# A change to a kernel

A Trainium2 kernel in raw Bass. Each change is traced through the code before it is run; then its result is given, and at the end why.

## The inputs

From the reference program:

~~~python
D_MODEL = 1024
BATCH = 1
SEQ = 256
DEPTH = 2
GRID_W = 64
CTX_LEN = 256
CHUNK = 64
GLA_HEADS = 4
GLA_DK = 64
GLA_DV = 128
GLA_GATE_RANK = 16
GLA_GATE_TAU = 16.0
ATT_Q_HEADS = 8
ATT_KV_HEADS = 2
ATT_HEAD_DIM = 64
ATT_GROUP = ATT_Q_HEADS // ATT_KV_HEADS
ROPE_AXIS_DIM = ATT_HEAD_DIM // 2
ROPE_THETA = 10000.0
Q_BLOCK = 128
HGRN_HEADS = 8
HGRN_DF = 128
HGRN_DV = D_MODEL // HGRN_HEADS
D_FF = ((8 * D_MODEL + 3 * 256 - 1) // (3 * 256)) * 256
EVEN_SIZES = (GLA_HEADS * GLA_DK, GLA_HEADS * GLA_DK, GLA_HEADS * GLA_DV, GLA_HEADS * GLA_DV, 2 * GLA_GATE_RANK,
              ATT_Q_HEADS * ATT_HEAD_DIM, ATT_KV_HEADS * ATT_HEAD_DIM, ATT_KV_HEADS * ATT_HEAD_DIM)
ODD_SIZES = (HGRN_HEADS * HGRN_DF,) * 3 + (HGRN_HEADS * HGRN_DV,) * 2
EVEN_MIX = GLA_HEADS * GLA_DV + ATT_Q_HEADS * ATT_HEAD_DIM
ODD_MIX = HGRN_HEADS * HGRN_DV
N_EVEN = (DEPTH + 1) // 2
N_ODD = DEPTH // 2
EPS = 1e-6
ADA_CHUNKS = 6
H_A = 8
Q_LORA = 256
KV_LORA = 128
NOPE_DIM = 64
def setup_inputs(seed=0):
    out = dict(first_inputs(seed))
    for name, value in second_inputs(seed + 1).items():
        if name != "x":
            out[name + "_2"] = value
    return out
def setup_inputs(seed=0):
    import zlib
    import numpy as np
    out = dict(_drawn_inputs(seed))
    spreads = {}
    factors = {'norm_post_mix': 3.748,
     'norm_pre_ffn': 3.39,
     'norm_post_ffn': 4.23,
     'gla_b_gate': 8.0,
     'gla_out_norm': 5.585,
     'att_q_norm': 8.0,
     'att_k_norm': 8.0,
     'hgrn_lower_bounds': 8.0,
     'hgrn_out_norm': 6.597,
     'norm1_g_2': 8.0,
     'norm2_g_2': 6.705,
     'mla_q_norm_g_2': 8.0,
     'mla_w_uq_2': 4.082,
     'mla_kv_norm_g_2': 8.0,
     'mla_qn_g_2': 8.0,
     'mla_kn_g_2': 8.0,
     's5_a_re_f_2': 64.0,
     's5_a_im_f_2': 59.496,
     's5_b_re_f_2': 64.0,
     's5_b_im_f_2': 64.0,
     's5_c_re_f_2': 64.0,
     's5_c_im_f_2': 64.0,
     's5_log_dt_f_2': 64.0,
     's5_a_re_b_2': 64.0,
     's5_a_im_b_2': 59.832,
     's5_b_re_b_2': 64.0,
     's5_b_im_b_2': 64.0,
     's5_c_re_b_2': 64.0,
     's5_c_im_b_2': 64.0,
     's5_log_dt_b_2': 64.0}
    for name, (base, spread) in spreads.items():
        noise = np.random.default_rng([zlib.crc32(name.encode()), seed]).standard_normal(out[name].shape)
        drawn = base * np.exp(spread * noise) if base else spread * noise
        out[name] = jnp.asarray(drawn.astype(out[name].dtype))
    for name, factor in factors.items():
        out[name] = (out[name] * factor).astype(out[name].dtype)
    return out
~~~

## The kernel

This version passes the check below. Parts that the changes do not touch are left out, as marked.

~~~python
from contextlib import ExitStack
import itertools
import math
import numpy as np
import concourse.bass as bass
from concourse import mybir
F32 = mybir.dt.float32
F32R = mybir.dt.float32r
U8 = mybir.dt.uint8
ALU = mybir.AluOpType
ACT = mybir.ActivationFunctionType
AX = mybir.AxisListType
D = 1024
KT = 8
T = 512
TC = 256
# ... lines 17 to 22 left out
    at = 0
# ... lines 24 to 39 left out
    at = 0
# ... lines 41 to 47 left out
    early, at = at, stay
# ... lines 49 to 59 left out
    def then_inc(self, sem, step):
        return self
# ... lines 62 to 65 left out
        self.sems, self.n, self.at, self.bank, self.ends = {}, {}, {}, {}, {}
# ... lines 67 to 80 left out
    def __init__(self, p, name, e, core=None, stage="start"):
        self.p, self.E, self.name, self.e, self.stage = p, p.E, name, e, stage
        self.core = {"seen": {}, "table": None, "turn": {}, "free": {}, "frees": {}} if core is None else core
        self.kind = stage.split(".")[-1]
        self.own = None
    def on(self, stage):
        return type(self)(self.p, self.name, self.e, self.core, stage)
    def sig(self, *key, bank=None):
        name = f"{self.kind}_{self.name}"
        n = self.E.up(name, (self.stage,) + key if key else None, 1)
        self.own = (name, n)
        if self.E.counting:
            self.E.ends[self.stage, self.name] = (name, n)
        if bank is not None:
            self.E.bank[(self.stage,) + key] = bank
        return self.E.sem(name), 1
# ... lines 97 to 104 left out
        return self.p.ps[self.E.bank[key]] if key in self.E.bank else None
# ... lines 106 to 111 left out
        for (stage, _), (name, n) in list(self.E.ends.items()):
# ... lines 113 to 117 left out
class Pe(Engine):
    def mm(self, out, w, x, start, stop):
        if self.e is None:
            return BLANK
        return self.e.matmul(out, w, x, start=start, stop=stop, skip_group_check=True)
    def mm3(self, out, w, x, start, stop):
        for n, (i, j) in enumerate(((0, 1), (0, 0), (1, 0))):
            ins = self.mm(out, w[i], x[j], start and n == 0, stop and n == 2)
        return ins
    def tr(self, out, a):
        if self.e is None:
            return BLANK
        return self.e.transpose(out, a, self.p.c("ident"))
    def take(self, lo=0, hi=8):
        i = lo + self.core["turn"].get((lo, hi), 0) % (hi - lo)
        self.core["turn"][lo, hi] = self.core["turn"].get((lo, hi), 0) + 1
        self.vacant(i)
        return i, self.p.ps[i]
    def vacant(self, i):
        if i in self.core["free"]:
            stage, key = self.core["free"][i]
            self.wait_ge(*key, of=stage)
    def until(self, i, *key):
        self.core["free"][i] = (self.stage, key)
class Vec(Engine):
    def tt(self, out, a, b, op):
        return BLANK if self.e is None else self.e.tensor_tensor(out, a, b, op)
    def mul(self, out, a, b):
        return self.tt(out, a, b, ALU.mult)
# ... lines 147 to 150 left out
    def ts(self, out, a, s1, op0, s2=None, op1=None):
# ... lines 152 to 155 left out
        return BLANK if self.e is None else self.e.scalar_tensor_tensor(out=out, in0=a, scalar=s, in1=b, op0=op0, op1=op1)
# ... lines 157 to 175 left out
    def act(self, out, a, func, scale=1.0, bias=0.0, accum=None):
        self.table(func)
        if self.e is None:
            return BLANK
        if accum is None:
            return self.e.activation(out, a, func, bias=bias, scale=scale)
        return self.e.activation(out, a, func, bias=bias, scale=scale, accum_out=accum)
    def copy(self, out, a, scale=None):
        if self.e is None:
            return BLANK
        return self.e.activation(out, a, ACT.Copy) if scale is None else self.e.activation(out, a, ACT.Copy, scale=scale)
# ... lines 187 to 195 left out
        for stage, key in self.core["frees"].get(i, ()):
# ... lines 197 to 207 left out
class Program:
    def __init__(self, nc, ctx, io):
        self.nc, self.ctx, self.io = nc, ctx, io
        self.E = Events(nc, ctx)
        sb = lambda n, shape, dt=F32: ctx.enter_context(nc.sbuf_tensor("sb_" + n, shape, dt))
# ... lines 213 to 215 left out
        self.X = sb("X", [128, KT, T])
# ... lines 217 to 221 left out
        self.RS = sb("RS", [128, T])
# ... lines 223 to 234 left out
        self.PS = ctx.enter_context(nc.psum_tensor("ps", [128, 8, 512], F32))
        self.ps = [self.PS[:, i, :] for i in range(8)]
# ... lines 237 to 241 left out
        a, _ = VEC[name]
# ... lines 243 to 246 left out
    def eps(self, rows=128):
        return self.v("eps")[0:rows, 0:1]
# ... lines 249 to 266 left out
    def __init__(self, room, at=0, end=None):
        self.room, self.at, self.end = room, at, end
# ... lines 269 to 280 left out
        a, _ = VEC["c"]
# ... lines 282 to 287 left out
    def act(self, act):
        act = act.on(self.name)
        act.wait_ge("vec")
        act.act(self.e, self.src, ACT.Exp, scale=-1.0).then_inc(*act.sig("exp"))
# ... lines 292 to 306 left out
class Mods:
    def __init__(self, p, n, W, bias, blk, l, pre, post, pre2, post2, pause, bufs, more_bufs=None, kn=2):
# ... lines 309 to 311 left out
        self.bias = VEC[bias][0] + 48 * l
        self.M, self.CO = p.MM[n % 2], p.COS[n % 2]
        self.loads = 3 * self.nq
        self.at = [bufs[g % len(bufs)] if g < 4 or more_bufs is None else more_bufs[g % len(more_bufs)] for g in range(self.loads)]
# ... lines 316 to 371 left out
    def act(self, act, parts=(0, 1, 2)):
        for r in parts:
            for _ in range((self.nq - 1) * (1 + self.pause) + 1):
                yield
            self.copy_act(act, r)
            for _ in range(self.pause):
                yield
            yield
            yield
            yield
    def cols_dve(self, dve, r):
# ... lines 383 to 388 left out
        i.then_inc(*e.sig("cols"))
        e.wait_ge()
        for j, (part, idx, name, one) in enumerate(self.rows):
# ... lines 392 to 406 left out
class Norm:
    def __init__(self, p, stage, n0, j, shift, mods, x=None, context=None, two=False):
        self.p, self.stage, self.n0, self.j, self.shift, self.mods = p, stage, n0, j, shift, mods
        self.x, self.bank = x, 6 if x is None else 0 if x[0] != "odd.res" else 3
        self.context, self.two = context, two
        self.s0 = n0 if context is None else TC
        self.first = p.room(11264, T)
    def coeffs(self, t, w):
        return self.mods.CO[:, self.j, w, t:t + 1], self.mods.M[:, 8 * self.shift + t, w:w + 1]
    def pe(self, pe):
        p, a = self.p, self.s0
        pe.vacant(self.bank)
        for t in range(1, KT, 2) if self.two else range(KT):
            pe.wait_ge("two" if self.two else "sq", t)
# ... lines 421 to 424 left out
    def pool(self, pool):
        if self.two:
            for t in range(1, KT, 2):
                pool.wait_ge("sq", t)
                a, b = self.p.H[:, t - 1, self.n0:T], self.p.H[:, t, self.n0:T]
                pool.add(a, a, b).then_inc(*pool.sig("two", t))
    def context_act(self, act):
        p, act = self.p, act.on(self.stage)
        act.wait_ge(*self.context[1:], of=self.context[0])
        for t in range(KT):
            act.act(p.H[:, t, 0:TC], p.X[:, t, 0:TC], ACT.Square).then_inc(*act.sig("csq", t))
            yield
    def context_pe(self, pe, ps):
        pe = pe.on(self.stage)
        for t in range(KT):
            pe.wait_ge("csq", t)
            i = pe.mm(ps[:, TC:T], self.p.c("ones"), self.p.H[:, t, 0:TC], t == 0, t == KT - 1)
        i.then_inc(*pe.sig("csum"))
    def context_root(self, act, ps):
        p, act = self.p, act.on(self.stage)
        act.wait_ge("csum")
        act.act(p.RS[:, 0:TC], ps[:, TC:T], ACT.Ln, scale=1.0 / D, bias=p.eps()).then_inc(*act.sig("clnsum"))
        act.wait_ge("clnsum")
        act.act(p.RS[:, 0:TC], p.RS[:, 0:TC], ACT.Exp, scale=-0.5).then_inc(*act.sig("crstd"))
    def head_act(self, act, meanwhile=None):
        p, a, rs = self.p, self.s0, self.p.RS[:, self.s0 - self.n0:T - self.n0]
        for t in range(KT):
            if self.x is not None:
                act.wait_ge(*self.x[1:], t, of=self.x[0])
            act.act(p.H[:, t, a:T], p.X[:, t, a:T], ACT.Square).then_inc(*act.sig("sq", t))
        if meanwhile is not None:
            meanwhile(act)
        act.wait_ge("sumsq")
        act.act(rs, p.ps[self.bank][:, 0:T - a], ACT.Ln, scale=1.0 / D, bias=p.eps()).then_inc(*act.sig("lnsum"))
        act.wait_ge()
        act.act(rs, rs, ACT.Exp, scale=-0.5).then_inc(*act.sig("rstd"))
    def act_shift(self, act, t):
        p, n0 = self.p, self.n0
        act.wait_ge("xn", t)
        for w, a, b in halves(n0):
            sc, sh = self.coeffs(t, w)
            i = act.act(p.H[:, t, a:b], p.H[:, t, a:b], ACT.Identity, scale=sc, bias=sh)
        i.then_inc(*act.sig("h", t))
# ... lines 468 to 478 left out
    def dve_one(self, dve, t):
        p, n0, n = self.p, self.n0, T - self.n0
        dve.mul(p.H[:, t, n0:T], p.X[:, t, n0:T], p.RS[:, 0:n]).then_inc(*dve.sig("xn", t))
    def dve_shift(self, dve, t):
        p, n0 = self.p, self.n0
        self.mods.wait_co(dve, self.j)
        dve.wait_ge("xn", t)
# ... lines 486 to 493 left out
    def act_part(self, act, k):
        p, n0, n = self.p, self.n0, T - self.n0
        act.wait_ge("h", k)
        act.copy(p.HP[:, 0, k, 0:n], p.H[:, k, n0:T]).then_inc(*act.sig("hi", k))
    def dve_part(self, dve, k):
# ... lines 499 to 501 left out
        dve.sub(p.HP[:, 1, k, 0:n], p.H[:, k, n0:T], p.HP[:, 0, k, 0:n].bitcast(F32)).then_inc(*dve.sig("hp", k))
    def flow_act(self, act, pieces):
# ... lines 504 to 506 left out
        for t in range(KT):
            if t == 0:
                act.wait_ge("xn", 0)
# ... lines 510 to 519 left out
    def flow_dve(self, dve, pieces):
# ... lines 521 to 523 left out
        for t in range(KT):
            if t == 0:
                dve.mul(self.first[:, 0:T - n0], p.X[:, 0, n0:T], p.RS[:, 0:T - n0]).then_inc(*dve.sig("xn", 0))
                self.mods.wait_co(dve, self.j)
                dve.wait_ge("xn", 0)
                for w, a, b in halves(n0):
                    sc, sh = self.coeffs(0, w)
                    i = dve.ts(p.H[:, 0, a:b], self.first[:, a - n0:b - n0], sc, ALU.mult, sh, ALU.add)
# ... lines 532 to 540 left out
            if t == 4:
                pieces.norm_dve(dve, 2)
        self.dve_part(dve, KT - 1)
class ByFour(Norm):
    @staticmethod
    def turned(x):
        return x.rearrange("p (n s) -> p s n", s=4)
    def part(self, t, w):
        return self.p.H[:, t, :].rearrange("p (s g n) -> p s g n", s=4, g=2)[:, :, 1 - w]
    def dve_one(self, dve, t):
        p = self.p
        h = p.H[:, t, :].rearrange("p (s n) -> p s n", s=4)
        dve.mul(h, self.turned(p.X[:, t, :]), self.turned(p.RS[:, :])).then_inc(*dve.sig("xn", t))
    def act_shift(self, act, t):
        act.wait_ge("xn", t)
        for w in range(2):
            sc, sh = self.coeffs(t, w)
            h = self.part(t, w)
            i = act.act(h, h, ACT.Identity, scale=sc, bias=sh)
        i.then_inc(*act.sig("h", t))
    def dve_shift(self, dve, t):
        self.mods.wait_co(dve, self.j)
        dve.wait_ge("xn", t)
        for w in range(2):
            sc, sh = self.coeffs(t, w)
            h = self.part(t, w)
            i = dve.ts(h, h, sc, ALU.mult, sh, ALU.add)
        i.then_inc(*dve.sig("h", t))
class Resid:
# ... lines 570 to 572 left out
        self.bank = 0 if down.banks is None else 4
        self.late = 6 if n0 == 0 else 8
        self.context = None
    def pe(self, pe):
        p, n, pe = self.p, T - self.n0, pe.on(self.name)
        banks = self.down.banks
# ... lines 579 to 611 left out
    def act(self, act):
        p, n0, n, act = self.p, self.n0, T - self.n0, act.on(self.name)
        for t in range(KT):
            if self.down.add:
                act.wait_ge("y", t)
            else:
                act.wait_ge("sum", self.down.c, t, of=self.src)
            act.act(self.sq[:, t, 0:n], self.src_of(t), ACT.Square).then_inc(*act.sig("sq", t))
        for t in range(4, self.late):
            self.gate_act(act, t)
        act.wait_ge("sumsq")
        rs = p.RS[:, n0:T]
        act.act(rs, p.ps[self.bank][:, 0:n], ACT.Ln, scale=1.0 / D, bias=p.eps()).then_inc(*act.sig("lnsum"))
        act.wait_ge("lnsum")
        act.act(rs, rs, ACT.Exp, scale=-0.5).then_inc(*act.sig("rstd"))
        for t in range(self.late, KT):
            self.gate_act(act, t)
        if self.context is not None:
            self.context.context_root(act, p.ps[self.bank])
    def add_up(self, dve, t):
        n = T - self.n0
        first = [g[0] for g in self.groups if t in g][0]
# ... lines 634 to 662 left out
class Pieces:
# ... lines 664 to 667 left out
        for n, (size, _) in enumerate(loads):
            self.list += [(n, c, c + 1024 >= size) for c in range(0, size, 1024)]
        self.last = [max(x for x, piece in enumerate(self.list) if piece[0] == n) for n in range(len(loads))]
# ... lines 671 to 682 left out
    def act_part(self, act, x):
        if x < len(self.list):
            n, c, _ = self.list[x]
            act.wait_ge("load", n)
            if x >= 4:
                act.wait_ge("used", x - 4)
            elif self.prior is not None:
                act.wait_ge("used", max(y for y in range(len(self.prior.list)) if y % 4 == x), of=self.prior.name)
# ... lines 691 to 723 left out
def down_loads(W, k0, k1):
    def load(a, kn):
        view = lambda s: s[:, 0:kn * D].rearrange("p (k n) -> p k n", k=kn)
        return kn * D, [(view, W[128 * a:128 * (a + kn), :].rearrange("(k p) n -> p k n", p=128))]
# ... lines 728 to 733 left out
def four_pe(p, pe, pieces, x, n, u, cols):
    bs = []
    for k in range(KT):
        if k % 2 == 0:
            y = next(pieces)
            pe.wait_ge("w", y)
            w = p.wp(y % 4)
        pe.wait_ge("hp", k)
        for a in range(4):
            if k == 0:
                bs.append(pe.take())
            b, ps = bs[a]
            c = cols(a, k) % 1024
            i = pe.mm3(ps[:, 0:n], [z[:, c:c + 128] for z in w], x(k), k == 0, k == KT - 1)
            if k == KT - 1:
                i.then_inc(*pe.sig("out", u, a, bank=b))
                pe.until(b, "taken", u, a)
        if k % 2 == 1:
            if k < KT - 1:
                i.then_inc(*pe.sig("used", y))
            else:
                pe.E.at[pe.stage, "used", y] = pe.E.at[pe.stage, "out", u, 3]
def tokens4_pe(p, pe, pieces, u, small=None):
    bs = []
    for k in range(KT):
        if k == 2 and small is not None:
            small.turn_pe(pe)
        if k % 2 == 0:
            y = next(pieces)
            pe.wait_ge("w", y)
            w = p.wp(y % 4)
        c = 512 * (k % 2)
        pe.wait_ge("hp", k)
        for a in range(4):
            if k == 0:
                bs.append(pe.take())
            b, ps = bs[a]
            i = pe.mm3(ps[:, :], [p.HP[:, z, k, 128 * a:128 * a + 128] for z in range(2)], [z[:, c:c + 512] for z in w], k == 0, k == KT - 1)
            if k == KT - 1:
                i.then_inc(*pe.sig("out", u, a, bank=b))
                pe.until(b, "taken", u, a)
        if k % 2 == 1:
            if k < KT - 1:
                i.then_inc(*pe.sig("used", y))
            else:
                pe.E.at[pe.stage, "used", y] = pe.E.at[pe.stage, "out", u, 3]
def narrow_pe(p, pe, pieces, u, blocks):
    bs = []
    for k in range(KT):
        if k % 2 == 0:
            y = next(pieces)
            pe.wait_ge("w", y)
            w = p.wp(y % 4)
        pe.wait_ge("hp", k)
        for a, (kind, c0, m, at, _) in enumerate(blocks):
            if k == 0:
                bs.append(pe.take())
            b, ps = bs[a]
            cut = [z[:, 512 * (k % 2) + c0:512 * (k % 2) + c0 + m] for z in w]
            if kind == "tokens":
                i = pe.mm3(ps[:, 0:m], [p.HP[:, z, k, 128 * at:128 * at + 128] for z in range(2)], cut, k == 0, k == KT - 1)
# ... lines 795 to 799 left out
        if k % 2 == 1:
            if k < KT - 1:
                i.then_inc(*pe.sig("used", y))
            else:
                pe.E.at[pe.stage, "used", y] = pe.E.at[pe.stage, "out", u, len(blocks) - 1]
class Small:
# ... lines 806 to 808 left out
    def pe(self, e, pieces):
        p, u = self.p, self.u
        (b0, ps0), (b1, ps1), (b2, ps2) = (e.take() for _ in range(3))
        for k in range(KT):
# ... lines 813 to 823 left out
            if k % 2 == 1:
                if k < KT - 1:
                    i.then_inc(*e.sig("used", y))
# ... lines 827 to 834 left out
    def turn_pe(self, e):
        p = self.p
        e.wait_ge("taken", self.u, 1)
        b, ps = e.take()
        for j in range(4):
            i = e.tr(ps[:, 128 * j:128 * j + 128], self.wide[:, 128 * j:128 * j + 128])
        i.then_inc(*e.sig("turned", bank=b))
        e.until(b, "values")
    def act(self, e):
        u = self.u
        ps = e.wait_ge("out", u, 0)
        for g in range(2):
            for h in range(2):
                i = e.copy(self.keys[64 * h:64 * h + 64, g, :], ps[64 * g:64 * g + 64, :])
        i.then_inc(*e.sig("taken", u, 0))
        ps = e.wait_ge("out", u, 1)
        e.copy(self.wide, ps[:, :]).then_inc(*e.sig("taken", u, 1))
        ps = e.wait_ge("out", u, 2)
        e.copy(self.z, ps[:, :]).then_inc(*e.sig("taken", u, 2))
    def turned_act(self, e):
        ps = e.wait_ge("turned")
        e.copy(self.values.rearrange("p j x -> p (j x)"), ps[:, :]).then_inc(*e.sig("values"))
class Down:
    def __init__(self, p, c, kt, n, x, bufs, Y, add=False, last=False, resid=None, banks=None):
        self.p, self.c, self.kt, self.n, self.x, self.bufs, self.Y, self.add, self.last, self.resid = p, c, kt, n, x, bufs, Y, add, last, resid
        self.banks = banks
    def at(self, t):
        if self.banks is None:
            return self.p.ps[t][:, 0:self.n]
        return self.p.ps[self.banks[t // 2]][:, 256 * (t % 2):256 * (t % 2) + self.n]
    def row_pe(self, pe, k, y, ts=tuple(range(KT))):
        p, c, last = self.p, self.c, k == self.kt - 1
        pe.wait_ge("w", y)
        pe.wait_ge("xp", c, k)
        w = p.wp(y % 4)
        for t in ts:
            at, x, first = self.at(t), self.bufs[k % len(self.bufs)], k == 0
            if first and self.banks is None:
                pe.vacant(t)
            elif first and t % 2 == 0:
                pe.vacant(self.banks[t // 2])
                at, x = p.ps[self.banks[t // 2]], p.hp(k, T)
            i = pe.mm3(at, [z[:, 128 * t:128 * t + 128] for z in w], x, first and (self.banks is None or t % 2 == 0), last)
            if last and self.banks is None:
                i.then_inc(*pe.sig("sum", c, t, bank=t))
                pe.until(t, "y", c, t)
            elif last and t % 2 == 1:
                i.then_inc(*pe.sig("sum", c, t))
                pe.E.at[pe.stage, "sum", c, t - 1] = pe.E.at[pe.stage, "sum", c, t]
        if last:
            pe.E.at[pe.stage, "used", y] = pe.E.at[pe.stage, "xused", c, k] = pe.E.at[pe.stage, "sum", c, KT - 1]
        else:
            i.then_inc(*pe.sig("used", y))
            pe.E.at[pe.stage, "xused", c, k] = pe.E.at[pe.stage, "used", y]
    def pe(self, pe, pieces):
        for k in range(self.kt):
            self.row_pe(pe, k, next(pieces))
    def act_part(self, act, k, ready):
        if k < self.kt:
            nb = len(self.bufs)
            ready(act, k)
            if k >= nb:
                act.wait_ge("xused", self.c, k - nb)
            elif self.c:
                act.wait_ge("sum", self.c - 1, KT - 1)
            act.copy(self.bufs[k % nb][0], self.x(k)).then_inc(*act.sig("xhi", self.c, k))
# ... lines 901 to 903 left out
    def act(self, act, ahead, ready, beside=()):
        beside = iter(beside)
        for k in range(self.kt):
            next(ahead)
            self.act_part(act, k + 3, ready)
            next(beside, None)
        self.end_act(act)
    def end_act(self, act):
        if not self.last and not self.resid:
            for t in range(1, KT, 2):
                ps = act.wait_ge("sum", self.c, t)
# ... lines 915 to 928 left out
    def end_dve(self, dve):
        p = self.p
        if self.resid:
            n0, j, mods = self.resid
            mods.wait_co(dve, j)
            for t in range(KT):
                ps = dve.wait_ge("sum", self.c, t)
# ... lines 936 to 938 left out
        elif not self.last:
            for t in range(0, KT, 2):
                ps = dve.wait_ge("sum", self.c, t)
                dve.copy(self.Y[:, t, :], ps[:, 0:self.n]).then_inc(*dve.sig("y", self.c, t))
class OutProj:
    def __init__(self, p, n, W, MIX, n0, norm, mods, order, ready, prior=None, free=None, banks=None):
# ... lines 945 to 948 left out
        self.down = Down(p, 0, KT, nt, lambda k: MIX[:, order[k], :], [p.hp(k, nt) for k in range(KT)], p.room2(0, KT, nt),
                         last=norm, resid=None if norm else (n0, 1, mods), banks=banks)
# ... lines 951 to 965 left out
    def row_pe(self, pe, k):
        ts = tuple(range(KT)) if k or self.down.banks else (3, 4, 5, 0, 1, 2, 6, 7)
# ... lines 968 to 973 left out
    def act(self, act, x0, k0):
        for k in range(KT):
            self.some_act(act, [k] if k >= x0 else [], [k] if k >= k0 else [])
        self.down.end_act(act.on(self.name))
        if self.resid:
            self.resid.act(act)
# ... lines 980 to 985 left out
class Swiglu:
    def __init__(self, p, l, n0, x, mods, prep=None):
# ... lines 988 to 996 left out
        def up_load(g):
            cols = slice(256 * g, 256 * g + 256)
# ... lines 999 to 1006 left out
        self.norm = Norm(p, self.name, n0, 2, 3, mods, x)
# ... lines 1008 to 1031 left out
    def act(self, act):
        n, e = self.n, act.on(self.name)
        self.norm.flow_act(e, self.pieces)
        ahead = self.pieces.act_ahead(e)
        for c, (a, b) in enumerate(self.parts):
            ready = lambda e, k, a=a: e.wait_ge("taken", (a + k) // 2, 2 * (k % 2) + 1)
            for g in range(a // 2, b // 2):
                for _ in range(4):
                    next(ahead)
                if g == b // 2 - 1:
                    self.downs[c].begin_act(e, ready)
                for m in range(2):
                    ps = e.wait_ge("out", g, 2 * m)
                    if g:
                        e.wait_ge("taken", g - 1, 2 * m + 1)
                    e.act(self.tmp[m], ps[:, 0:n], ACT.Silu).then_inc(*e.sig("taken", g, 2 * m))
            self.downs[c].act(e, ahead, ready, self.end_act(act) if self.down.c == c else ())
        self.resid.act(act)
# ... lines 1050 to 1095 left out
        self.norm = Norm(p, self.name, n0, 2, 3, mods, x, two=n0 == 0)
# ... lines 1097 to 1115 left out
    def act(self, act):
        n, e = self.n, act.on(self.name)
        self.norm.flow_act(e, self.pieces)
        ahead = self.pieces.act_ahead(e)
        for c, (a, b) in enumerate(self.parts):
            ready = lambda e, k, a=a: e.wait_ge("squared", a + k)
            for g in range(a // 4, b // 4):
                for _ in range(4):
                    next(ahead)
                if g == b // 4 - 1:
                    self.downs[c].begin_act(e, ready)
                if c and g == a // 4:
                    e.wait_ge("xp", c - 1, self.downs[c - 1].kt - 1)
                for m in range(4):
                    ps = e.wait_ge("out", g, m)
                    e.act(self.G[:, 4 * g + m - a, :], ps[:, 0:n], ACT.Relu).then_inc(*e.sig("taken", g, m))
            self.downs[c].act(e, ahead, ready)
# ... lines 1133 to 1156 left out
    def __init__(self, p, name, loads, mods, outs, x=None, context=None):
        self.p, self.name, self.outs, self.early = p, name, outs, x is None
        self.pieces = Pieces(p, name, loads)
        self.norm = Norm(p, name, 0, 0, 0, mods, x, context)
    def sp(self, sp, first=0):
# ... lines 1162 to 1168 left out
        for u, (kind, outs) in enumerate(self.outs):
# ... lines 1170 to 1178 left out
    def act(self, e):
        if self.early:
            self.norm.mods.wait_co(e, self.norm.j)
            for t in range(KT):
                if t % 2 == 1:
                    self.norm.act_shift(e, t)
                if t in self.FIRST:
                    self.pieces.act_part(e, self.FIRST.index(t))
                self.norm.act_part(e, t)
        else:
            self.norm.flow_act(e, self.pieces)
        ahead = self.pieces.act_ahead(e)
        small = None
        for u, (kind, outs) in enumerate(self.outs):
            for _ in range(4):
                next(ahead)
            if kind == "small":
                small = outs
                small.act(e)
                continue
            if small is not None and u == small.u + 1:
                small.turned_act(e)
            for a, out in enumerate(outs):
                ps = e.wait_ge("out", u, a)
                if kind == "narrow":
                    rows, _, m, at, dst = out
                    i = e.copy(dst, ps[:, 0:m] if rows == "tokens" else ps[at:m, :])
                else:
                    dst, func, scale = out
                    i = e.act(dst, ps[:, :], func, scale=scale)
                i.then_inc(*e.sig("taken", u, a))
# ... lines 1210 to 1225 left out
        for _ in beside:
            pass
class Levels:
    def __init__(self, p, tag, before, q, ks, F, c0, nc, scale, heads, bufs, lo, hi, ready):
        self.p, self.tag, self.before, self.q, self.ks, self.F, self.c0, self.nc = p, tag, before, q, ks, F, c0, nc
        self.scale, self.heads, self.bufs, self.lo, self.hi, self.ready = scale, heads, bufs, lo, hi, ready
# ... lines 1232 to 1244 left out
    def products_pe(self, pe, m):
        nc, tag = self.nc, self.tag
        E, U, V = self.bufs[m % 2]
        pe.wait_ge("U", tag, m)
        pe.wait_ge("V", tag, m)
        bs = [pe.take(self.lo, self.hi) for _ in self.heads]
        for c in range(nc):
            cs = slice(128 * c, 128 * c + 128)
# ... lines 1253 to 1264 left out
    def used(self, e, m):
        e.wait_ge("prod", self.tag, m, len(self.heads) - 1)
    def decay_act(self, act, n):
        E = self.bufs[n % 2][0]
        act.wait_ge("split", self.tag, n)
        act.act(E, E, ACT.Exp, scale=self.scale).then_inc(*act.sig("E", self.tag, n))
    def act(self, act):
        for n in range(self.N + 2):
            if n < self.N:
                self.decay_act(act, n)
            yield
    def keys_pool(self, pool, m):
        tag, nc, c0, nz = self.tag, self.nc, self.c0, self.N
        E, U, V = self.bufs[m % 2]
# ... lines 1279 to 1315 left out
        E = self.bufs[n % 2][0]
# ... lines 1317 to 1323 left out
        both = lambda x, step, w: bass.AP(x.tensor, x.offset, [list(x.ap[0]), [step, 2], [2 * L, 64 * nc // L], w])
# ... lines 1325 to 1330 left out
        E, U, V = self.bufs[m % 2]
# ... lines 1332 to 1351 left out
    def done(self, e, h):
        e.wait_ge("P", self.tag, self.N - 1, h)
class Across:
    def __init__(self, p, tag, before, q, ks, F, q0, nq, scale, W, Q, heads, chunks, lo, hi):
        self.p, self.tag, self.before, self.q, self.ks, self.F, self.q0, self.nq = p, tag, before, q, ks, F, q0, nq
        self.scale, self.W, self.Q, self.heads, self.chunks, self.lo, self.hi = scale, W, Q, heads, chunks, lo, hi
# ... lines 1358 to 1400 left out
    def groups(self, h):
        pb, sz = self.heads[h][0:2]
        K = lambda s, j: self.W[s][pb:pb + sz, 128 * j:128 * j + 128]
        X = lambda s, j: self.W[2 + s][pb:pb + sz, j, :]
# ... lines 1405 to 1431 left out
class Folded(Levels):
# ... lines 1433 to 1437 left out
    def diagonal_pe(self, pe):
# ... lines 1439 to 1442 left out
        b, ps = pe.take(self.lo, self.hi)
        for c in range(nc):
            cs = slice(128 * c, 128 * c + 128)
# ... lines 1446 to 1449 left out
    def products_pe(self, pe, m):
        tag, E = self.tag, self.buf(m)
        pe.wait_ge("E", tag, m)
        pe.wait_ge("V", tag, m)
        b, ps = pe.take(self.lo, self.hi)
        for c in range(self.nc):
            cs = slice(128 * c, 128 * c + 128)
# ... lines 1457 to 1460 left out
        E = self.buf(n)
# ... lines 1462 to 1465 left out
        L, E, F, K = LEVELS[n], self.buf(n), self.F, self.K
# ... lines 1467 to 1470 left out
        both = lambda x, step, w: bass.AP(x.tensor, x.offset, [list(x.ap[0]), [step, 2], [2 * L, 64 * nc // L], w])
# ... lines 1472 to 1478 left out
        E = self.buf(m)
# ... lines 1480 to 1515 left out
        self.sums = slice(0, n) if hi else slice(n, 2 * n)
    def pe(self, pe):
        pe.wait_ge("osq", self.tag)
        b, ps = pe.take(self.lo, self.hi) if self.hi else (self.lo, self.p.ps[self.lo])
# ... lines 1520 to 1522 left out
    def act(self, act, *key):
        self.square(act, *key)
        self.root(act)
    def square(self, act, *key):
        ps = act.wait_ge(*key)
# ... lines 1528 to 1530 left out
        ps = act.wait_ge("osum", self.tag)
        act.act(r, ps[:, self.sums], ACT.Ln, scale=1.0 / 128, bias=self.p.eps()).then_inc(*act.sig("oln", self.tag))
        act.wait_ge()
        act.act(r, r, ACT.Exp, scale=-0.5).then_inc(*act.sig("or", self.tag))
    def dve(self, dve, *key):
        ps = dve.wait_ge(*key)
# ... lines 1537 to 1547 left out
        b, ps = pe.take(self.lo, self.hi)
# ... lines 1549 to 1554 left out
        ps = act.wait_ge("hsum", self.tag)
# ... lines 1556 to 1558 left out
    def act(self, act):
        self.square(act)
        self.root(act)
# ... lines 1562 to 1566 left out
        self.p, self.tag, self.x, self.K, self.mat, self.cs, self.sn = p, tag, x, K, mat, cs, sn
# ... lines 1568 to 1570 left out
        b, ps = pe.take(self.lo, self.hi)
# ... lines 1572 to 1575 left out
        ps = dve.wait_ge("rot", self.tag)
# ... lines 1577 to 1583 left out
        self.p, self.tag, self.units, self.scale, self.st = p, tag, units, scale, st
# ... lines 1585 to 1681 left out
class Even:
    LAG = 4
    def __init__(self, p, mods, next_mods, before, params):
        self.p, self.mods, self.more, self.before, self.params = p, mods, next_mods, before, params
        io = p.io
        W = io["even_w_in"][0]
# ... lines 1688 to 1712 left out
        bufs = [(low(2, T), low(T), low(T)) for _ in range(2)]
# ... lines 1714 to 1732 left out
        xs = [(kk[:, 0, :], "ak_n"), (self.aq[:, 0, :], "aq_n"), (self.aq[:, 1, :], "aq_n"),
# ... lines 1734 to 1745 left out
        done = [("even.gla", ("o", (h // 2, h % 2))) for h in range(4)] + [("even.att", ("att", 0, m)) for m in range(4)]
# ... lines 1747 to 1892 left out
    def pe(self, pe):
# ... lines 1894 to 1899 left out
        for s in range(self.steps):
            t, t1, t2, n, n1 = self.unit(s), self.unit(s - 1), self.unit(s - 2), self.item(s), self.item(s - 1)
# ... lines 1902 to 1929 left out
    def act(self, act):
        e = act.on("even.in")
        e.fence(*self.before)
        self.proj.act(e)
        act.fence("even.in")
        g, a, A = act.on("even.gla"), act.on("even.att"), self.attend
        for s in range(self.steps):
            t, t1, t2, n, n1 = self.unit(s), self.unit(s - 1), self.unit(s - 2), self.item(s), self.item(s - 1)
            mods, r, k = self.late_mods(s)
            if k == 3:
                mods.copy_act(act, r)
            if n is not None:
                self.square_act(a, n)
            if n1 is not None:
                self.root_act(a, n1)
            self.gates_act(g, s)
            if t1 is not None:
                A.copy_one(a, t1, 0)
            if t is not None:
                A.exps(a, t)
            if t2 is not None:
                A.gather(a, t2)
            if self.halving(s):
                m, h = self.halving(s)
                self.levels[m].decay_act(g, h)
            self.linear_act(g, s)
            if t1 is not None:
                A.copy_one(a, t1, 1)
            if s >= self.steps - 3:
                self.out.some_act(act, *self.EARLY[s - self.steps + 3])
        self.out.act(act, 3, 5)
# ... lines 1961 to 2003 left out
class Odd:
    def __init__(self, p, mods, next_mods, before):
        self.p, self.mods, self.more, self.before = p, mods, next_mods, before
        W = self.W = p.io["odd_w_in"][0]
# ... lines 2008 to 2015 left out
        bufs = [place(2, TC) for _ in range(3)]
# ... lines 2017 to 2073 left out
    def project_pe(self, pe, h):
        p, e = self.p, pe.on("odd.in")
        banks, done = (0, 5, 1, 2), (("q", h), ("og", h), ("sb", h, 0), ("sb", h, 1))
# ... lines 2077 to 2261 left out
    def act(self, act):
        e = act.on("odd.in")
        self.norm.flow_act(e, self.pieces)
        ahead = self.pieces.act_ahead(e)
        for u in range(2):
            for _ in range(4):
                next(ahead)
            for a in range(4):
                ps = e.wait_ge("out", u, a)
                e.copy(self.V[:, 4 * u:4 * u + 4, a, :], ps[:, :].rearrange("p (h x) -> p h x", h=4)).then_inc(*e.sig("taken", u, a))
        e.wait_ge("lbmax")
        e.act(self.ex, self.ex, ACT.Exp).then_inc(*e.sig("lbexp"))
        more = self.more.act(act)
        together(self.pieces_act(ahead), self.project_act(act, 0))
        for h in range(8):
            together(*([self.pieces_act(ahead)] if h < 7 else []), self.out_act(act, h), self.mix_act(act, h),
                     self.cross_act(act, h), self.read_act(act, h - 1), *([self.project_act(act, h + 1)] if h < 7 else []), steps(more, 11))
        together(self.read_act(act, 7), more)
        self.out.act(act, 10, 7)
# ... lines 2281 to 2296 left out
class Mla:
    LAG = 5
    def __init__(self, p, mods, next_mods, before):
        self.p, self.mods, self.more, self.before = p, mods, next_mods, before
        io = p.io
        W = io["w_in_2"][0]
# ... lines 2303 to 2343 left out
        D = [za[:, 0:1024], za[:, 1024:2048], za[:, 3072:4096], place(1024)]
# ... lines 2345 to 2347 left out
        done = [("mla.lat", ("att", 0, m)) for m in range(4)] + [("mla.ret", ("mix", m)) for m in range(4)]
# ... lines 2349 to 2352 left out
    def place_free(self, e, x):
        last = len(self.attend.units) - 1
# ... lines 2355 to 2468 left out
    def retention_pe(self, e, s):
# ... lines 2470 to 2493 left out
        if scores is not None:
# ... lines 2495 to 2497 left out
            bs = [e.take(0, 3) for _ in range(2)]
# ... lines 2499 to 2590 left out
    def pe(self, pe):
# ... lines 2592 to 2596 left out
        for s in range(self.steps):
            t, t1, t2, n, n1 = self.unit(s), self.unit(s - 1), self.unit(s - 2), self.item(s), self.item(s - 1)
# ... lines 2599 to 2623 left out
    def act(self, act):
# ... lines 2625 to 2632 left out
        for s in range(self.steps):
            t, t1, t2, n, n1 = self.unit(s), self.unit(s - 1), self.unit(s - 2), self.item(s), self.item(s - 1)
# ... lines 2635 to 2733 left out
    def act(self, act):
        e = act.on("params.prep")
        e.wait_ge("ldt")
        e.act(self.dt, self.ldt[:, 2], ACT.Exp).then_inc(*e.sig("dt"))
        e.wait_ge("re")
        e.act(self.mag, self.re, ACT.Exp).then_inc(*e.sig("mag"))
        e.act(self.out[:, :, 512:544], self.re, ACT.Exp, scale=4.0).then_inc(*e.sig("r4"))
        e.wait_ge("th")
        e.act(self.s, self.th, ACT.Sin).then_inc(*e.sig("sin"))
        e.act(self.x, self.th, ACT.Abs).then_inc(*e.sig("abs"))
        e.wait_ge("quarter")
        e.act(self.c, self.x, ACT.Sin).then_inc(*e.sig("cos"))
# ... lines 2746 to 2955 left out
class S5:
# ... lines 2957 to 2959 left out
    def __init__(self, p, mods, before, params):
# ... lines 2961 to 2977 left out
        last = place(1024)
# ... lines 2979 to 2989 left out
    def glu_load(self, g):
        W = self.p.io["s5_w_glu_2"][0]
# ... lines 2992 to 3006 left out
    def sp(self, sp):
# ... lines 3008 to 3030 left out
        def load_last_CA():
            e.wait_ge("turned", 3, 2, 1)
# ... lines 3033 to 3055 left out
    def turn_pe(self, e, u):
        e.wait_ge("W", u)
        for i in range(2):
            for s in range(4):
# ... lines 3060 to 3064 left out
                m.then_inc(*e.sig("turned", u, s, i, bank=b))
                e.until(b, "Wb", u, s, i)
    def turn_act(self, e, u):
        if u:
            e.wait_ge("bu", u - 1, 3, 1)
        for i in range(2):
            for s in range(4):
                ps = e.wait_ge("turned", u, s, i)
                e.copy(self.Wb[:, :, s, i, :], ps[:, :].rearrange("p (f x) -> p f x", f=4)).then_inc(*e.sig("Wb", u, s, i))
                yield
    def inputs_pe(self, e, u):
        d, fh = divmod(u, 2)
        U = self.p.H
        for i in range(2):
            e.wait_ge("Wb", u, 3, i)
            bs = [e.take(4 * i, 4 * i + 4) for j in range(4)]
            for f in range(4):
                e.wait_ge("h", 4 * fh + f, of="s5.in")
                for s in range(4):
                    for j, (b, ps) in enumerate(bs):
# ... lines 3085 to 3090 left out
                        m = e.mm(o, self.Wb[32 * j:32 * j + 32, f, s, i, :], v, s == 0, s == 3)
                        if f == 3 and s == 3:
                            m.then_inc(*e.sig("bu", u, j, i, bank=b))
                            e.until(b, "V", u, j, i)
    def inputs_act(self, e, u):
        if u >= 2:
            e.wait_ge("y", u - 2, 3)
        for i in range(2):
            for j in range(4):
                ps = e.wait_ge("bu", u, j, i)
                e.copy(self.V[u % 2][:, i, 512 * j:512 * j + 512], ps[:, :]).then_inc(*e.sig("V", u, j, i))
    def scan_dve(self, e, u):
        d, fh = divmod(u, 2)
        pr, pi = (self.Pf[u % 2][:, 2048 * i:2048 * i + 2048] for i in range(2))
        T1, T2, v3 = self.T1, self.T2, self.v3
# ... lines 3106 to 3164 left out
    def outputs_pe(self, e, u):
# ... lines 3166 to 3170 left out
        outs = []
# ... lines 3172 to 3220 left out
    def pe(self, pe):
# ... lines 3222 to 3236 left out
        for y in range(16):
            g, h = y // 4, y // 2 % 2
            if y % 2 == 0:
                bs = [e.take(4 * h, 4 * h + 4) for _ in range(2)]
            e.wait_ge("w", y)
            w = p.wp(y % 4)
            for k in range(4 * (y % 2), 4 * (y % 2) + 4):
                e.wait_ge("gp", k)
                for x, (b, ps) in enumerate(bs):
                    c = 256 * (k % 4) + 128 * x
                    m = e.mm3(ps[:, 0:TC], [z[:, c:c + 128] for z in w], self.gp(k), k == 0, k == KT - 1)
# ... lines 3248 to 3250 left out
            if y % 2 == 0:
                m.then_inc(*e.sig("used", y))
            else:
                e.E.at[e.stage, "used", y] = e.E.at[e.stage, ("zb", "za")[h], 2 * g + 1]
    def act(self, act):
        p, e = self.p, act.on("s5.in")
        self.norm.head_act(e)
        self.mods.wait_co(e, 0)
        turns = self.turn_act(act.on("s5.scan"), 0)
        for t, n in ((1, 4), (3, 2), (5, 2), (7, 0)):
            for _ in range(n):
                next(turns)
            self.norm.act_shift(e, t)
        e = act.on("s5.scan")
        for step in self.ORDER:
            what, u = step.split()
            if what == "turn":
                at_once(self.turn_act(e, int(u)))
            elif what == "inputs":
                self.inputs_act(e, int(u))
            elif what == "response":
                self.response_act(e, int(u))
            elif what == "collect" and int(u) < 3:
                self.collect_act(e, int(u))
        e = act.on("s5.glu")
        self.pieces.act_first(act)
        for f in range(8):
            e.wait_ge("all", f, of="s5.scan")
# ... lines 3279 to 3295 left out
    def dve(self, dve):
# ... lines 3297 to 3318 left out
        for g in range(4):
            for y in range(4 * g, 4 * g + 4):
                self.pieces.dve_part(e, y + 3)
            for x in (2 * g, 2 * g + 1):
# ... lines 3323 to 3326 left out
                X = p.X[:, x, TC:T]
                e.stt(X, self.O[:, x, :], self.mods.CO[:, 1, 0, x:x + 1], X, ALU.mult, ALU.add).then_inc(*e.sig("x", x))
# ... lines 3329 to 3349 left out
    def act(self, act):
        self.start.act(act)
        self.params.act(act)
        act.on(Start.name).wait_ge("x")
        self.norm.head_act(act.on(self.norm.stage))
        together(self.mods.act(act, (0,)))
# ... lines 3356 to 3496 left out
def program(nc, p):
    first = ("pre_mix", "post_mix", "pre_ffn", "post_ffn")
# ... lines 3499 to 3518 left out
    _, _, ffn0, odd, ffn1, mla, mlp0, s5, mlp1 = stages
# ... lines 3520 to 3564 left out
~~~

## The check

Each version is built for the chip and then run in the instruction-level simulator with its race detector on. The run must end, and the outputs must be finite and agree with the reference within bounds. A version can fail by a data race, a semaphore race, a deadlock, NaN or inf, wrong values, a read of memory that it has not written, or a refusal by the build. The simulator fills memory that was never written with NaN and refuses most reads of bytes that still belong to an earlier tile.

## Change 1, to the kernel above

~~~diff
--- before.py
+++ after.py
@@ -124,6 +124,12 @@
         for n, (i, j) in enumerate(((0, 1), (0, 0), (1, 0))):
             ins = self.mm(out, w[i], x[j], start and n == 0, stop and n == 2)
         return ins
+    def two3(self, outs, ws, xs, start, stop):
+        last = [None, None]
+        for n, (i, j) in enumerate(((0, 1), (0, 0), (1, 0))):
+            for m, (b, r) in enumerate(((0, 0), (1, 64), (1, 0), (0, 64))):
+                last[b] = self.mm(outs[b], ws[b][i][r:r + 64], xs[b][j][r:r + 64], start and n == 0 and m < 2, stop and n == 2 and m >= 2)
+        return last
     def tr(self, out, a):
         if self.e is None:
             return BLANK
@@ -739,20 +745,21 @@
             pe.wait_ge("w", y)
             w = p.wp(y % 4)
         pe.wait_ge("hp", k)
-        for a in range(4):
+        for a in (0, 2):
             if k == 0:
-                bs.append(pe.take())
-            b, ps = bs[a]
-            c = cols(a, k) % 1024
-            i = pe.mm3(ps[:, 0:n], [z[:, c:c + 128] for z in w], x(k), k == 0, k == KT - 1)
-            if k == KT - 1:
-                i.then_inc(*pe.sig("out", u, a, bank=b))
-                pe.until(b, "taken", u, a)
+                bs += [pe.take() for _ in range(2)]
+            cs = [cols(a + z, k) % 1024 for z in range(2)]
+            two = pe.two3([bs[a + z][1][:, 0:n] for z in range(2)], [[z[:, c:c + 128] for z in w] for c in cs], [x(k)] * 2, k == 0, k == KT - 1)
+            i = two[0]
+            for z in range(2) if k == KT - 1 else ():
+                b = bs[a + z][0]
+                two[1 - z].then_inc(*pe.sig("out", u, a + 1 - z, bank=bs[a + 1 - z][0]))
+                pe.until(b, "taken", u, a + z)
         if k % 2 == 1:
             if k < KT - 1:
                 i.then_inc(*pe.sig("used", y))
             else:
-                pe.E.at[pe.stage, "used", y] = pe.E.at[pe.stage, "out", u, 3]
+                pe.E.at[pe.stage, "used", y] = pe.E.at[pe.stage, "out", u, 2]
 def tokens4_pe(p, pe, pieces, u, small=None):
     bs = []
     for k in range(KT):
@@ -764,19 +771,20 @@
             w = p.wp(y % 4)
         c = 512 * (k % 2)
         pe.wait_ge("hp", k)
-        for a in range(4):
+        for a in (0, 2):
             if k == 0:
-                bs.append(pe.take())
-            b, ps = bs[a]
-            i = pe.mm3(ps[:, :], [p.HP[:, z, k, 128 * a:128 * a + 128] for z in range(2)], [z[:, c:c + 512] for z in w], k == 0, k == KT - 1)
-            if k == KT - 1:
-                i.then_inc(*pe.sig("out", u, a, bank=b))
-                pe.until(b, "taken", u, a)
+                bs += [pe.take() for _ in range(2)]
+            two = pe.two3([bs[a + z][1][:, :] for z in range(2)], [[p.HP[:, y, k, 128 * b:128 * b + 128] for y in range(2)] for b in (a, a + 1)],
+                          [[z[:, c:c + 512] for z in w]] * 2, k == 0, k == KT - 1)
+            i = two[0]
+            for z in range(2) if k == KT - 1 else ():
+                two[1 - z].then_inc(*pe.sig("out", u, a + 1 - z, bank=bs[a + 1 - z][0]))
+                pe.until(bs[a + z][0], "taken", u, a + z)
         if k % 2 == 1:
             if k < KT - 1:
                 i.then_inc(*pe.sig("used", y))
             else:
-                pe.E.at[pe.stage, "used", y] = pe.E.at[pe.stage, "out", u, 3]
+                pe.E.at[pe.stage, "used", y] = pe.E.at[pe.stage, "out", u, 2]
 def narrow_pe(p, pe, pieces, u, blocks):
     bs = []
     for k in range(KT):
@@ -867,22 +875,30 @@
         pe.wait_ge("w", y)
         pe.wait_ge("xp", c, k)
         w = p.wp(y % 4)
-        for t in ts:
+        x, first = self.bufs[k % len(self.bufs)], k == 0
+        for t, t2 in zip(ts[0::2], ts[1::2]) if self.banks is None else ():
+            if first:
+                pe.vacant(t)
+                pe.vacant(t2)
+            two = pe.two3([self.at(t), self.at(t2)], [[z[:, 128 * b:128 * b + 128] for z in w] for b in (t, t2)], [x] * 2, first, last)
+            i, done = two[0], t
+            if last:
+                two[1].then_inc(*pe.sig("sum", c, t2, bank=t2))
+                two[0].then_inc(*pe.sig("sum", c, t, bank=t))
+                pe.until(t, "y", c, t)
+                pe.until(t2, "y", c, t2)
+        for t in ts if self.banks is not None else ():
             at, x, first = self.at(t), self.bufs[k % len(self.bufs)], k == 0
-            if first and self.banks is None:
-                pe.vacant(t)
-            elif first and t % 2 == 0:
+            if first and t % 2 == 0:
                 pe.vacant(self.banks[t // 2])
                 at, x = p.ps[self.banks[t // 2]], p.hp(k, T)
-            i = pe.mm3(at, [z[:, 128 * t:128 * t + 128] for z in w], x, first and (self.banks is None or t % 2 == 0), last)
-            if last and self.banks is None:
-                i.then_inc(*pe.sig("sum", c, t, bank=t))
-                pe.until(t, "y", c, t)
-            elif last and t % 2 == 1:
+            i = pe.mm3(at, [z[:, 128 * t:128 * t + 128] for z in w], x, first and t % 2 == 0, last)
+            done = t
+            if last and t % 2 == 1:
                 i.then_inc(*pe.sig("sum", c, t))
                 pe.E.at[pe.stage, "sum", c, t - 1] = pe.E.at[pe.stage, "sum", c, t]
         if last:
-            pe.E.at[pe.stage, "used", y] = pe.E.at[pe.stage, "xused", c, k] = pe.E.at[pe.stage, "sum", c, KT - 1]
+            pe.E.at[pe.stage, "used", y] = pe.E.at[pe.stage, "xused", c, k] = pe.E.at[pe.stage, "sum", c, done]
         else:
             i.then_inc(*pe.sig("used", y))
             pe.E.at[pe.stage, "xused", c, k] = pe.E.at[pe.stage, "used", y]
~~~

### Trace

1. The diff, hunk by hunk.
   - `two3` is new. For each of three (i, j) terms it issues four matmuls over 64-row halves of the operands, alternating between two output banks.
   - `four_pe` takes banks in pairs, calls `two3`, signals `out` in the order a+1, a, and aliases `used` to `out, u, 2`.
   - `tokens4_pe` is altered the same way, with HP as weights and W as the moving operand.
   - `Down.row_pe` pairs `ts` when `banks is None`, signals `sum` t2 then t, and aliases `used`/`xused` to `sum, c, done`. The banked form is kept in its own loop.

2. `two3` by hand for one pair, with banks B0 and B1:
   - n=0: (B0, rows 0-63, start), (B1, rows 64-127, start), (B1, rows 0-63), (B0, rows 64-127).
   - n=1: the same four without start.
   - n=2: the same four, with stop on the last two.

   Is every product formed once? Each bank gets both halves of K for each of (0,1), (0,0), (1,0), so the sums equal the old 128-row ones up to rounding.

3. Do the start flags damage a partial sum? At k=0, B0's first write is m=0 and B1's first is m=1, each with start, and each writes M=128 columns, so all four quadrants. A start clears the bits of its own bank only, and the pair always uses two different banks: consecutive `take()` results, or t and t2. The second half then accumulates. At k=7, n=2, stop falls on m=2 for B1 and m=3 for B0, the last write of each. The values are right if the writes are serial.

4. Are the operands legal? The stationary operand is `ws[b][i][r:r + 64]`, [64,128]. The moving one is `xs[b][j][r:r + 64]`, [64,n]. Both start at partition 0 or both at 64, so the row tiles match. The output has 128 partitions and at most 512 fp32, one bank. `x(k)` and `w` hold the same high/low pairs `mm3` indexed.

5. Are the completion signals right? In `four_pe` at k=7, a=0: z=0 signs `out,u,1` on `two[1]` (m=2), then z=1 signs `out,u,0` on `two[0]` (m=3). Count order equals issue order. At a=2 the signals are `out,u,3`, then `out,u,2`, so the last matmul carries `out,u,2`, and the alias for `used` names it. For k=1,3,5 `i = two[0]` is the last issued matmul. The bank recorded for each key is that key's own. `E.ends` also ends on the last instruction, so a fence stays complete.

6. Does a loop name leak in `tokens4_pe`? `y` and `b` are rebound only inside comprehensions, which have their own scope. `y` still indexes the piece in `sig("used", y)`. Small's three banks, the four token banks and the `turn_pe` bank make eight, as before.

7. `Down.row_pe` by hand. Usual pairs are (0,1), (2,3), (4,5), (6,7). OutProj's k=0 order gives (3,4), (5,0), (1,2), (6,7). Eight entries pair evenly. Each bank's `vacant` wait precedes its first write. Could waiting for bank 0 before writing bank 5 close a cycle? The same waits were already all inside this row, and no signal for another engine lies between them in the row. No new cycle appears in the printed lines.

8. The last row signals sum 7 before sum 6. `act_part` waits `act.wait_ge("sum", self.c - 1, KT - 1)` before refilling the x buffers for the next chunk. Sum 7 now fires at m=2 of the last term, while m=3, with output t=6, still reads rows 64-127 of `bufs[(kt-1) % nb][0]`. Is that a write after an unfinished read? `ready(act, k)` comes first: it waits for `taken` or `squared` of group entries a+k of the new chunk. Those follow `out` signals of the new chunk's up projection. If PE issues that projection after the earlier down rows, matmuls completing in program order cover m=3. The Swiglu `pe` lines are left out, so the issue order cannot be confirmed; the printed `act` order, groups and then down per part, agrees with it.

9. Other readers of sum: `Resid.act` waits for each t by name, and the square of t=6 waits for its own later count. `done` is 7 in the banked loop, where sum 7 is still last.

10. Now the neighbours within `two3`. Row tile 0 and row tile 64 occupy different row groups, so their matmuls run concurrently; the Trainium skill's tensor engine page puts their starts about 4 ns apart. Take n=512. (B0, r0) starts at 0, (B1, r64) about 4 ns later. (B1, r0) needs row group 0-63, which frees when (B0, r0) has streamed. At that moment (B1, r64) still has its final few nanoseconds to stream. Both write B1, partitions 0-127.

11. Does something separate them? Nothing stands between the two `self.mm` calls: no wait, no semaphore. Program order on the TensorE queue gives ordered starts and ends, not disjoint execution across row tiles. The same meeting repeats between (B0, r64) of one term and (B0, r0) of the next. It also repeats from one k to the next when the pair is revisited.

12. The Trainium skill's PSUM page states that different row tiles may not access one PSUM bank at the same time, that software must synchronise them, and that two such writes into one bank and quadrant raise the collision error. The alternation keeps the intended partners (m=0 with m=1, m=2 with m=3) on different banks. It leaves m=1 and m=2 on the same bank with different row tiles, back to back.

13. Does passing code do this anywhere printed? In `inputs_pe` row tile 32j always goes to its own bank `bs[j]`. `Levels.products_pe` takes one bank per head. The printed code therefore shows no accumulation of two row tiles in one bank; some of the PE lines are left out.

14. Weighing. Arithmetic, flags, signal order, aliases and operand shapes hold. The sum 7 wait is covered by `ready` as far as printed. The remaining fault is the unordered pair of row-tile writes into one bank, present from the first `four_pe`, `tokens4_pe` or unbanked `Down` call on every schedule. The forecast is a PSUM bank conflict reported as a data race. The doubt is whether the detector tracks row tiles on one engine's queue; if it does not, the values come out right and the version passes.

Verdict before the run: it fails with a data race (chance of passing: 36 in 100).

### Result

The version failed with a data race.

~~~text
PsumBankConflict: PSUM bank conflict (core 0): PE WRITE(ps) and the earlier PE WRITE(ps) both use PSUM bank 1, partitions 0-31, and nothing orders them: the earlier instruction is PE instruction #46 and engine PE is only synchronized with PE instructions through #44. PSUM collision: two Tensor Engine matmuls from different row tiles (stationary operands at SBUF partitions 64 and 0, tiling mode 64x128) write the same PSUM bank quadrant (partitions 0-127 and 0-127) without ordering. The PE array runs different row tiles of one tiling mode concurrently; on trn2 this is NRT error 1004 (PSUM_COLLISION) at 4 or more fp32 columns per matmul and silently wrong sums at 1-2 columns.
Prior Instruction I-4258 :  PE Matmult out=[dt.float32@ps_set+512:[[4096, 128], [1, 512]]] in=[dt.float32r@sb_HP_set+528384:[[8192, 64], [1, 512]], dt.float32r@sb_WP_set+524416:[[8192, 64], [1, 128]]] start_tensor_calc=True stop_tensor_calc=False tile_size=(64, 128) tile_position=(64, 0) 
Current Instruction I-4259 :  PE Matmult out=[dt.float32@ps_set+512:[[4096, 128], [1, 512]]] in=[dt.float32r@sb_HP_set+4096:[[8192, 64], [1, 512]], dt.float32r@sb_WP_set+128:[[8192, 64], [1, 128]]] start_tensor_calc=False stop_tensor_calc=False tile_size=(64, 128) tile_position=(0, 0) 
~~~

## Trying a fix

Steps 10 to 12 found this. I-4258 is m=1 at position (64, 0) and I-4259 is m=2 at (0, 0), both on `outs[1]`, bank 1. PE is synchronized only through #44, short of #46. `two3` must finish one row assignment before swapping rows.

~~~diff
--- before.py
+++ after.py
@@ -127,7 +127,11 @@
     def two3(self, outs, ws, xs, start, stop):
         last = [None, None]
-        for n, (i, j) in enumerate(((0, 1), (0, 0), (1, 0))):
-            for m, (b, r) in enumerate(((0, 0), (1, 64), (1, 0), (0, 64))):
-                last[b] = self.mm(outs[b], ws[b][i][r:r + 64], xs[b][j][r:r + 64], start and n == 0 and m < 2, stop and n == 2 and m >= 2)
+        for half, pair in enumerate((((0, 0), (1, 64)), ((1, 0), (0, 64)))):
+            if half:
+                last[1].then_inc(*self.sig())
+                self.wait_ge()
+            for n, (i, j) in enumerate(((0, 1), (0, 0), (1, 0))):
+                for b, r in pair:
+                    last[b] = self.mm(outs[b], ws[b][i][r:r + 64], xs[b][j][r:r + 64], start and n == 0 and half == 0, stop and n == 2 and half == 1)
         return last
     def tr(self, out, a):
@@ -877,5 +881,5 @@
         w = p.wp(y % 4)
         x, first = self.bufs[k % len(self.bufs)], k == 0
-        for t, t2 in zip(ts[0::2], ts[1::2]) if self.banks is None else ():
+        for t, t2 in zip(ts[1::2], ts[0::2]) if self.banks is None else ():
             if first:
                 pe.vacant(t)
~~~

Each call swaps row tiles once, behind a wait on its first six matmuls. Every caller has at least two pairs, so the next pair's wait also orders this pair's second half before its bank returns. Exchanging t and t2 makes sum 7 the last signal again, so it covers every read of the x buffers. The new risks are keyless `sig` and argumentless `wait_ge` on PE, whose bodies are partly hidden, and waiters on `out, u, 3`, which still fires before the last matmul. Chance of passing: 77 in 100.

The patched version passed the check.

The run confirms that one wait between the halves, with the next pair's wait, satisfies the check; the patched version was not run on a chip. It cures the fault and keeps `two3`, giving up overlap across the swap of row halves. The `zip` exchange was not tested alone, so its need is unproven. `four_pe` and `tokens4_pe` still signal `out, u, 3` before `out, u, 2`, another place to mend if a reader takes 3 as the last.

## Why change 1 failed

The Trainium skill's PSUM page gives the deciding rule: two row tiles may not write one bank at the same time, and software must keep them apart. Queue order alone does not. Before the change, `mm3` used operands over all 128 rows, so each bank in these three functions accumulated from one row tile.

A chip would be harmed: at 512 columns that page gives error 1004.

The trace in hindsight. Steps 10 to 12 decided it.

Step 11 goes too far in one claim if a back-to-back meeting is meant: "It also repeats from one k to the next when the pair is revisited". In `four_pe`, the 12 matmuls of the other pair lie between. No semaphore there orders the two either, but the back-to-back meetings are all inside one `two3` call: m=1 with m=2 of each term, and m=3 with m=0 of the next term.

Step 8 rested on the left-out Swiglu `pe` lines, and whether its early `sum` signal did harm stays unsettled; the patched version signals 6 before 7 again. The closing doubt, "whether the detector tracks row tiles", is settled: it does.

To carry over. When a 128-row contraction is split into row tiles at partitions 0 and 64, list the output bank of each matmul in issue order. Matmuls from different row tiles of one tiling mode that write the same bank and quadrant need a real ordering between them, and queue order does not give it.
